# A change to a kernel

A Trainium2 kernel in raw Bass. Each change is traced through the code before it is run; then its result is given, and at the end why.

## The inputs

From the reference program:

~~~python
D_MODEL = 1024
BATCH = 1
SEQ = 512
DEPTH = 2
DEC_BATCH = 8
DEC_SEQ = 8
PAST_LEN = 2048
PAGE_SIZE = 128
N_EVEN = (DEPTH + 1) // 2
N_ODD = DEPTH // 2
ALPHA = (2 * DEPTH) ** 0.25
BETA = (8 * DEPTH) ** -0.25
LN_EPS = 1e-5
RMS_EPS = 1e-6
F32 = jnp.float32
A_WIDTH = D_MODEL // 2
POOL_WINDOWS = (2, 4, 8, 16)
A_GROUPS = len(POOL_WINDOWS)
A_GROUP_DIM = A_WIDTH // A_GROUPS
POOL_BUF = max(POOL_WINDOWS) - 1
B_WIDTH = D_MODEL // 2
B_HEADS = 4
B_HEAD_DIM = B_WIDTH // B_HEADS
CHUNK = 128
EVEN_IN = A_WIDTH + 2 * B_WIDTH
C_WIDTH = D_MODEL // 2
C_HEAD_DIM = 64
C_HEADS = C_WIDTH // C_HEAD_DIM
C_DECAY_LORA = 64
C_ICLR_LORA = 64
C_GATE_LORA = 128
C_COLS = 3 * C_WIDTH + C_DECAY_LORA + C_ICLR_LORA + C_GATE_LORA
RWKV_GN_EPS = 64e-5
D_HEADS = 8
D_NOPE = 64
D_ROPE = 32
D_VDIM = 64
Q_LORA = 256
KV_LORA = 128
D_WIDTH = D_HEADS * D_VDIM
D_COLS = Q_LORA + KV_LORA + D_ROPE
ODD_IN = C_COLS + D_COLS
MLA_SCALE = (D_NOPE + D_ROPE) ** -0.5
ROPE_BASE = 10000.0
~~~

The reference program's inputs, by name, type and shape:

~~~text
x_prompt: float32 [1, 512, 1024]
x_sample: float32 [8, 8, 1024]
state_pool_buf: float32 [1, 8, 15, 512]
state_rwkv: float32 [1, 8, 8, 64, 64]
state_shift: float32 [1, 8, 1, 1792]
cache_ckv: float32 [1, 160, 128, 128]
cache_kpe: float32 [1, 160, 128, 32]
page_table: int32 [8, 16]
ln_g: float32 [2, 2, 1024]
ln_b: float32 [2, 2, 1024]
w_in_even: float32 [1, 1024, 1536]
pool_w: float32 [1, 4, 128, 128]
pool_scale: float32 [1, 512]
sgu_ln_g: float32 [1, 512]
sgu_ln_b: float32 [1, 512]
sgu_w: float32 [1, 4, 128, 128]
sgu_b: float32 [1, 4, 128]
w_out_even: float32 [1, 1024, 1024]
w_in_odd: float32 [1, 1024, 2208]
rwkv_mu: float32 [1, 1792]
rwkv_w0: float32 [1, 512]
rwkv_w2: float32 [1, 64, 512]
rwkv_a0: float32 [1, 512]
rwkv_a2: float32 [1, 64, 512]
rwkv_g2: float32 [1, 128, 512]
rwkv_kk: float32 [1, 512]
rwkv_ka: float32 [1, 512]
rwkv_rk: float32 [1, 512]
rwkv_gn_g: float32 [1, 512]
rwkv_gn_b: float32 [1, 512]
mla_gq: float32 [1, 256]
mla_gkv: float32 [1, 128]
mla_wuq: float32 [1, 256, 768]
mla_wuk: float32 [1, 8, 128, 64]
mla_wuv: float32 [1, 8, 128, 64]
w_out_odd: float32 [1, 1024, 1024]
w_router: float32 [1024, 16]
router_bias: float32 [16]
w_gate: float32 [2, 16, 1024, 256]
w_up: float32 [2, 16, 1024, 256]
w_down: float32 [2, 16, 256, 1024]
~~~

## The kernel

This version passes the check below. Parts that the changes do not touch are left out, as marked.

~~~python
from contextlib import ExitStack
import numpy as np
import concourse.bass as bass
from concourse import mybir
ALU = mybir.AluOpType
ACT = mybir.ActivationFunctionType
AX = mybir.AxisListType
F32 = mybir.dt.float32
P = 128
D_MODEL = 1024
KC = D_MODEL // P
SEQ = 512
DEC_B, DEC_T = 8, 8
NS = DEC_B * DEC_T
T = SEQ + NS
ROWS = [P] * (SEQ // P) + [NS]
NT = len(ROWS)
# ... lines 18 to 33 left out
HD = 64
# ... lines 35 to 38 left out
N_EXP, EPG, NG = 16, 4, 4
# ... lines 40 to 44 left out
BIG = 1e30
SLOT = 2048
NSLOT = 5
def constant_table():
# ... lines 49 to 66 left out
    put("future", np.where(t <= i, 0.0, BIG))
# ... lines 68 to 92 left out
    put("unseen", np.where(seen, 0.0, BIG).reshape(P, -1))
# ... lines 94 to 97 left out
    put("iota", np.tile(np.arange(N_EXP) - float(N_EXP), (P, 1)))
# ... lines 99 to 127 left out
    before = lambda *names: [(name, t - 1, 0) for name in names] if t > 0 else []
    after = lambda *names: halves(t + 1, *names)
# ... lines 130 to 137 left out
    before = lambda *names: [(name, t - 1, 0) for name in names]
# ... lines 139 to 174 left out
FRONT = [("o", 0), ("p", 0), ("o", 1), ("mT", 0), ("p", 1), ("rt", 0), ("o", 2), ("mT", 1), ("p", 2), ("rt", 1),
         ("o", 3), ("mT", 2), ("p", 3), ("rt", 2), ("o", 4), ("p", 4), ("mT", 3), ("pos", 0), ("rt", 3),
         ("mT", 4), ("rt", 4), ("pos", 1)]
EARLY = [("o", 0), ("p", 0), ("o", 1), ("p", 1)]
FRONTS = [FRONT, [("mT", 0), ("o", 2), ("rt", 0)] + FRONT[FRONT.index(("mT", 1)):]]
assert sorted(EARLY + FRONTS[1]) == sorted(FRONT)
BATCHES = [(0, 3), (3, NT)]
C_ORDER = [12, 13, 4, 5, 6, 7, 0, 1, 2, 3, 8, 9, 10, 11]
PREPARE_JOBS = {"c": 2, "decay": 1, "iclr": 2, "norm": 2, "dT": 1, "bonus": 2, "cum": 1}
PREPARE = ([("c", 0), ("rms", 0), ("c", 1), ("ranks", 0), ("rope", 0), ("c", 2), ("iclr", 0), ("iclr", 1), ("decay", 0),
            ("latents", 0), ("c", 3), ("iclr", 2), ("iclr", 3), ("decay", 1), ("decay", 2), ("dT", 0), ("dT", 1), ("dT", 2),
            ("c", 4), ("dT", 3), ("dT", 4), ("decay", 3), ("decay", 4), ("key", 0), ("c", 5), ("key", 1), ("c", 6),
            ("norm", 0), ("key", 2), ("c", 7), ("norm", 1), ("key", 3), ("c", 8), ("norm", 2), ("bon", 0), ("bon", 1),
# ... lines 188 to 191 left out
for layer in range(LAYERS):
# ... lines 193 to 218 left out
def job(name, i=0):
    first, n = JOBS[name]
    assert 0 <= i < n, (name, i)
    return first + i
# ... lines 223 to 238 left out
BLOCKS = []
FIRST_EXPERT_BLOCK = []
BLOCK_AT = {}
def block(key, last_job):
    BLOCK_AT[key] = len(BLOCKS)
    BLOCKS.append((key, last_job))
# ... lines 245 to 248 left out
for layer in range(LAYERS):
    if layer == 1:
        for i, n in enumerate((7, 8, 6, 2, 3, 0, 1, 4, 5)):
            block(("oin", n), job(f"c{C_ORDER.index(2 * n + 1)}", 1) if n < 7 else job(f"dtok{NT - 1}"))
            if i % 3 == 2:
                for _ in range(2):
                    block(("scratch", f"{i}{_}"), None)
# ... lines 256 to 266 left out
LOADED = [n for n, (key, _) in enumerate(BLOCKS) if key[0] != "scratch"]
# ... lines 268 to 279 left out
def pack(spec, width, parts):
    out = np.zeros((P, width), np.float32)
# ... lines 282 to 285 left out
def lay_out(i):
    f = lambda name: np.asarray(i[name])
    rep = lambda a: np.broadcast_to(a.reshape(1, -1), (P, a.size))
# ... lines 289 to 368 left out
def program(nc, A, outs):
    ctx = ExitStack()
    with ctx:
# ... lines 372 to 386 left out
        work = sb("work", WORK)
# ... lines 388 to 436 left out
        logits_ready = sem("logits_ready")
        scores_ready = sem("scores_ready")
# ... lines 439 to 485 left out
        def bank(n, *shape):
            b = banks[n % NBANK]
            if not shape:
                return b[:, :]
            m = int(np.prod(shape))
            names = "abcd"[:len(shape)]
            v = b[:, 0:m]
            if len(shape) > 1:
                v = v.rearrange(f"p ({' '.join(names)}) -> p {' '.join(names)}", **dict(zip(names, shape)))
            return v
# ... lines 496 to 500 left out
        def take(eng, n):
            eng.wait_ge(filled[n % NBANK], n // NBANK + 1)
        def give(ins, n):
            ins.then_inc(emptied[n % NBANK], 1)
        def landed(eng, first, count):
            for n in range(max(first, first + count - NBANK), first + count):
                eng.wait_ge(emptied[n % NBANK], n // NBANK + 1)
# ... lines 508 to 526 left out
        def weights(pe, key):
            n = BLOCK_AT[key]
# ... lines 529 to 533 left out
            def step(ins):
                count[0] += 1
                ins.then_inc(s, 1)
                eng.wait_ge(s, count[0])
# ... lines 538 to 573 left out
        for _ in range(8):
# ... lines 575 to 578 left out
        score, biased, t0, t1, sel, gates, logit, both = g_
# ... lines 580 to 582 left out
        gs, gt, gm = (view(work, o + NT * NG * i, NT, NG) for i in range(3))
        o += 3 * NT * NG
        s1 = view(work, o, NT)
# ... lines 586 to 669 left out
        BG, KG = ([heads(2) for _ in range(2)] for _ in range(2))
        m_ = {k: heads() for k in ("M2", "N4", "M4", "XB", "W", "U", "V", "Q")}
        m_["A"], m_["GV"], m_["N2"], m_["XA"] = AG[:, 0], AG[:, 1], NX[:, 0], NX[:, 1]
        of_tile = [{k: heads() for k in ("Nd", "No", "Md", "G2")} for _ in range(2)]
# ... lines 674 to 679 left out
        E, FT, diag = (by_chunk(heads()) for _ in range(3))
# ... lines 681 to 743 left out
        def _(sp):
# ... lines 745 to 757 left out
            while n < len(BLOCKS):
                key = BLOCKS[n][0]
# ... lines 760 to 766 left out
                if key == ("scratch", 0):
# ... lines 768 to 779 left out
                if key[0] in ("w_gu", "w_down") and n - NSLOT >= FIRST_EXPERT_BLOCK[key[1]]:
                    layer = key[1]
# ... lines 782 to 808 left out
        def _(pool):
            def ln_params(k):
                pool.dma_start(lnp[:, :], A["ln"][k].partition_broadcast(P)).then_inc(ln_loaded, 16)
            def pool_mixture(layer):
                pool.wait_ge(rows_cleared, 16)
                pool.wait_ge(early_rows, layer + 1)
                for tile in range(NT):
                    if tile == BATCHES[1][0]:
# ... lines 817 to 835 left out
            def recurrence():
                pool.wait_ge(scaled_ready, 2 * NT)
                for tile in range(NT):
                    r = ROWS[tile]
                    d = of_tile[tile % 2]
                    for half in range(2):
                        one = c("ident64", r).unsqueeze(1).broadcast_to([r, 4, HD])
                        landed(pool, rec("bA", tile, half), 1)
                        pool.tensor_tensor(d["XA"][0:r, half], one, d["Nd"][0:r, half], ALU.subtract).then_inc(x0_ready, 1)
                    take(pool, rec("kA", tile, 1))
                    for a in (beta, kappa):
                        if tile < SAMPLE:
                            at = a[:, :, tok(tile)].rearrange("p j (c t) -> p j c t", c=2)
                            by = dec[:, :, 2 * tile:2 * tile + 2].unsqueeze(3).broadcast_to([P, 4, 2, CH])
                        else:
                            at = a[:, :, tok(tile)].rearrange("p j (b t) -> p j b t", b=DEC_B)
                            by = decS.unsqueeze(3).broadcast_to([P, 4, DEC_B, DEC_T])
                        pool.tensor_tensor(at, at, by, ALU.mult).then_inc(decayed, 1)
                    if tile < SAMPLE:
                        if tile > 0:
                            landed(pool, rec("EQ", tile - 1, 0), 2)
                        one = c("ident64").unsqueeze(1).unsqueeze(1).broadcast_to([P, 4, 2, HD])
                        by = dec[:, :, 2 * tile:2 * tile + 2].unsqueeze(3).broadcast_to([P, 4, 2, HD])
                        pool.tensor_tensor(diag, one, by, ALU.mult).then_inc(diag_ready, 1)
                    else:
# ... lines 861 to 867 left out
                        by = decS.unsqueeze(3).broadcast_to([P, 4, DEC_B, HD])
# ... lines 869 to 893 left out
            pool.dma_start(xrows[0:N_EXP * P].rearrange("(e p) d -> p e d", p=P), zero.unsqueeze(1).broadcast_to([P, N_EXP, D_MODEL]))\
# ... lines 895 to 918 left out
            kpe_of = kpeT[64:96, 0:SEQ].unsqueeze(1).broadcast_to([D_ROPE, 4, SEQ])
# ... lines 920 to 950 left out
        def _(pe):
# ... lines 952 to 969 left out
            def mixture(layer):
                L = f"{layer}."
                def router_logits(tile):
                    n = job(f"{L}rt{tile}")
# ... lines 974 to 981 left out
                def rows_before(batch):
                    n = job(f"{L}pos{batch}")
                    pos = bank(n, 3, N_EXP)
                    pe.wait_ge(counted, 2 * layer + batch + 1)
                    claim(pe, n)
                    at = work[:, both_at + N_EXP * 3 * batch:both_at + N_EXP * 3 * batch + 3 * N_EXP]
# ... lines 988 to 990 left out
                for kind, at in FRONTS[layer]:
# ... lines 992 to 999 left out
                    elif kind == "rt":
# ... lines 1001 to 1434 left out
            def attention(name, at):
# ... lines 1436 to 1513 left out
                    for b in range(DEC_B):
                        i = pe.matmul(bank(n, 4, NS)[rows[b % 2], b // 2, :], qlatS[:, b].rearrange("p h t -> p (h t)"),
                                      ckvT[:, SEQ:T], start=True, stop=True)
                    done(i, n)
                    claim(pe, n + 1)
                    for b in range(DEC_B):
                        i = pe.matmul(bank(n + 1, 4, NS)[rows[b % 2], b // 2, :], qpeS[0:32, b].rearrange("p h t -> p (h t)"),
                                      kpeT[0:32, SEQ:T], start=True, stop=True, tile_position=(0, HD * (b % 2)))
                    done(i, n + 1)
                elif name == "Sb":
                    for b in (2 * at, 2 * at + 1):
                        pe.wait_ge(keys_loaded[b % NPGB], 16 * (b // NPGB + 1))
                    for half in range(2):
                        for g in (2 * half, 2 * half + 1):
                            claim(pe, n + g)
                            for s, b in enumerate((2 * at, 2 * at + 1)):
                                pe.matmul(bank(n + g)[rows[s], :], qlatS[:, b].rearrange("p h t -> p (h t)"),
                                          kt[b % NPGB][:, 4 * g:4 * g + 4, :], start=True, stop=False)
                        for g in (2 * half, 2 * half + 1):
                            of = slice(32 * g, 32 * g + 32)
                            for s, b in enumerate((2 * at, 2 * at + 1)):
                                i = pe.matmul(bank(n + g)[rows[s], :], qpeS[of, b].rearrange("p h t -> p (h t)"),
                                              kr[b % NPGB][of, :], start=False, stop=True, tile_position=(32 * g, HD * s))
                            done(i, n + g)
                elif name == "Tb":
                    before = job(f"Sb{at}")
                    landed(pe, before, 4)
                    for g in range(5):
                        claim(pe, n + g)
                        for k in range(4 if g < 4 else 0):
                            i = pe.transpose(bank(n + g, 4, P)[:, k, :], sS[:, g, P * k:P * k + P], ident)
                        if g == 4:
                            i = pe.transpose(bank(n + g)[0:NS, 0:P], sOwn, ident)
                        done(i, n + g)
                elif name == "Ob":
                    landed(pe, job(f"Tb{at}"), 5)
                    for b in (2 * at, 2 * at + 1):
                        pe.wait_ge(values_loaded[b % NPGB], 16 * (b // NPGB + 1))
                    claim(pe, n)
                    for k in range(NPG):
                        for s, b in enumerate((2 * at, 2 * at + 1)):
                            pe.matmul(bank(n)[rows[s], 0:P], pTs[:, k, rows[s]], kv[b % NPGB][:, k, :],
                                      start=(k == 0), stop=False)
                    for s in range(2):
                        i = pe.matmul(bank(n)[rows[s], 0:P], pTo[0:NS, rows[s]], ckv[0:NS, NT - 1, :], start=False, stop=True)
                    done(i, n)
                elif name == "oT":
                    landed(pe, job(f"Ob{at}"), 1)
                    claim(pe, n)
                    done(pe.transpose(bank(n)[:, 0:P], oS, ident), n)
                elif name == "1.o":
                    for u in range(N_UNIT if at == 0 else 0):
                        landed(pe, job(f"O{u}"), 1)
                    half_output(1, 0, at)
                elif name == "1.p":
                    half_output(1, 1, at)
                elif name == "ydS":
                    for k in range(DEC_B // 2):
                        landed(pe, job(f"oT{k}"), 1)
                    claim(pe, n)
                    for h in range(NH):
                        i = pe.matmul(bank(n)[rows[h % 2], NS * (h // 2):NS * (h // 2) + NS], wuv[:, HD * h:HD * h + HD],
                                      oTs[:, h].rearrange("p b t -> p (b t)"), start=True, stop=True)
                    done(i, n)
                else:
                    assert False, name
            if LAYERS > 1:
                odd()
                mixture(1)
        @block.scalar
        def _(act):
            step = stepper(act, act_step)
            def copy_xT(name, tile):
                for g in range(2):
                    n = job(name, g)
                    take(act, n)
                    give(act.copy(xT[:, 4 * g:4 * g + 4, tok(tile)], bank(n, 4, P)[:, :, 0:ROWS[tile]]), n)
            def norm(k, tile):
                r = ROWS[tile]
                act.wait_ge(ln_var, NT * k + tile + 1)
# ... lines 1594 to 1601 stand in the diff
                    if (layer, tile) != (1, 0):
                        norm(2 * layer, tile)
                    if tile == 3:
                        router_scores(layer, 0)
                    copy_xT(f"{L}mT{tile}", tile)
                router_scores(layer, 1)
                act.wait_ge(ln_done, (2 * layer + 1) * NT)
                for tile in range(NT):
                    r = ROWS[tile]
                    act.activation(acc[0:r, tile, :], x[0:r, tile, :], ACT.Copy, scale=ALPHA).then_inc(acc_and_gates, 1)
                flag = is_crowded(act, layer)
                with act.If(flag > 0):
                    act.wait_ge(scattered[layer], 32 * NT)
                    for e in range(N_EXP):
                        for m in range(2):
                            for s, (a, nn) in enumerate(SPLITS):
                                n = job(f"{L}e{e}", 4 * m + 2 * s)
                                take(act, n)
                                give(act.activation(hg[:, e % 2, m, a:a + nn], bank(n)[:, 0:nn], ACT.Silu), n)
                    if layer == LAYERS - 1:
                        for tile in range(NT):
                            norm(2 * layer + 1, tile)
                with act.Else():
                    def load_rows(e):
                        act.dma_start(xg[:, e % NXG, :], xrows[P * e:P * e + P, :]).then_inc(xg_loaded[layer][e % NXG], 16)
                    def store_rows(e):
                        landed(act, ejob(layer, e, "D0"), 2)
                        act.dma_start(yrows[P * e:P * e + P, :], yS[:, e % NYS, :]).then_inc(y_stored[layer][e % NYS], 16)
                    act.wait_ge(scattered[layer], 32 * NT)
                    for e in range(NXG):
                        load_rows(e)
                    if layer == LAYERS - 1:
                        act.wait_ge(acc_and_gates, NT * LAYERS)
                        for tile in range(1, NT):
                            r = ROWS[tile]
                            for k in range(2):
                                act.activation(gate_matrix[0:r, tile - 1, k, 0:r], ident[0:r, 0:r], ACT.Copy,
                                               scale=gate2[0:r, tile, k:k + 1]).then_inc(acc_and_gates, 1)
                    for e in range(-1, N_EXP + 1):
                        if e + 1 < N_EXP:
                            n = ejob(layer, e + 1, "T0")
                            take(act, n)
                            give(act.copy(xgT[:, (e + 1) % 2, 0:4, :], bank(n, 4, P)), n)
                        if e > 0:
                            n = ejob(layer, e - 1, "HT")
                            take(act, n)
                            give(act.copy(hTS[:, (e - 1) % 2, :, :], bank(n, 2, P)), n)
                        if 0 <= e < N_EXP:
                            n = ejob(layer, e, "GU")
                            take(act, n)
                            if e > 0:
                                landed(act, ejob(layer, e - 1, "GU"), 1)
                            act.activation(hgS, bank(n)[:, 0:D_EXP], ACT.Silu).then_inc(silu_done[layer], 1)
                            if e + NXG < N_EXP:
                                take(act, ejob(layer, e, "T1"))
                                load_rows(e + NXG)
                            if e > 1:
                                store_rows(e - 2)
                        if e > 0:
                            n = ejob(layer, e - 1, "D0")
                            if e == N_EXP:
                                store_rows(N_EXP - 2)
                            if e - 1 >= NYS:
                                act.wait_ge(y_stored[layer][(e - 1) % NYS], 16 * ((e - 1) // NYS))
                            take(act, n)
                            give(act.copy(yS[:, (e - 1) % NYS, 0:512], bank(n)), n)
                    store_rows(N_EXP - 1)
                    if layer == LAYERS - 1:
                        for tile in range(NT):
                            norm(2 * layer + 1, tile)
            def gate(m):
                for s, (a, nn) in enumerate(HALVES):
                    n = au_job(m, s)
                    take(act, n)
                    give(act.activation(uT[:, m - 4, a:a + nn], bank(n)[:, 0:nn], ACT.Gelu), n)
            def pool_group(g):
                for s, (a, nn) in enumerate(SPLITS):
                    n = job(f"pool{g}", s)
                    take(act, n)
                    give(act.activation(cat[:, g, a:a + nn], bank(n)[:, 0:nn], ACT.Copy, scale=pscale[:, g:g + 1]), n)
# ... lines 1682 to 1714 left out
            def prepare(name, at):
# ... lines 1716 to 1729 left out
                elif name == "decay":
                    r = ROWS[at]
                    landed(act, n, 1)
                    act.activation(ld[at][0:r, :], ld[at][0:r, :], ACT.Sigmoid).then_inc(ld_ready, 1)
                elif name == "iclr":
                    for s, (a, nn) in enumerate(SPLITS):
                        take(act, n + s)
                        give(act.activation(beta[:, at, a:a + nn], bank(n + s)[:, 0:nn], ACT.Sigmoid, bias=a0[:, at:at + 1]),
# ... lines 1738 to 1748 left out
                elif name == "cum":
# ... lines 1750 to 1752 left out
                    if i == 0:
                        act.activation(xs[:, 13, :], xs[:, 13, :], ACT.Sigmoid).then_inc(act_step, 1)
# ... lines 1755 to 1853 left out
                    for g in range(4):
                        give(act.activation(sS[:, g, :], bank(n + g), ACT.Exp, scale=-1.0, bias=peakS,
                                            accum_out=sum5[:, g:g + 1]), n + g)
                elif name == "Tb":
                    if at > 0:
                        take(act, job(f"Ob{at - 1}"))
                    for g in (0, 2, 4):
                        take(act, n + g)
                        if g < 4:
                            give(act.copy(pTs[:, 4 * g:4 * g + 4, :], bank(n + g, 4, P)), n + g)
                        else:
                            give(act.copy(pTo[0:NS], bank(n + g)[0:NS, 0:P]), n + g)
                elif name == "scale":
                    norm(2, at)
                elif name == "oT":
                    take(act, n)
                    for s in range(2):
                        i = act.copy(oTs[:, :, 2 * at + s, :], ofpair(n)[:, s])
                    give(i, n)
            if LAYERS > 1:
                odd()
                mixture(1)
        @block.vector
        def _(dve):
            step = stepper(dve, dve_step)
            def row_stats(k, tile):
                r = ROWS[tile]
                for half in range(2):
                    i = dve.bn_stats(bn6[0:r, tile, half, :], acc[0:r, tile, 512 * half:512 * half + 512])
                step(i)
                step(dve.bn_aggr(mv[0:r, tile, :], bn6[0:r, tile, :, :]))
                dve.tensor_scalar(rstd[0:r, tile:tile + 1], mv[0:r, tile, 1:2], LN_EPS, None, ALU.add).then_inc(ln_var, 1)
            def sum_stats(tile):
                r = ROWS[tile]
                for half in range(2):
                    n = sum_job(tile, half)
                    take(dve, n)
                    i = dve.bn_stats(bn6[0:r, tile, half, :], bank(n)[0:r, :])
                step(i)
                step(dve.bn_aggr(mv[0:r, tile, :], bn6[0:r, tile, :, :]))
                dve.tensor_scalar(rstd[0:r, tile:tile + 1], mv[0:r, tile, 1:2], LN_EPS, None, ALU.add).then_inc(ln_var, 1)
            def center(k, tile):
                r = ROWS[tile]
                dve.wait_ge(ln_loaded, 16 * (k + 1))
                step(dve.scalar_tensor_tensor(x[0:r, tile, :], acc[0:r, tile, :], mv[0:r, tile, 0:1], lnp[0:r, 0:D_MODEL],
                                              ALU.subtract, ALU.mult))
            def center_sum(tile):
                r = ROWS[tile]
                dve.wait_ge(ln_loaded, 16 * 2 * LAYERS)
                for half in range(2):
                    cols = slice(512 * half, 512 * half + 512)
                    i = dve.scalar_tensor_tensor(x[0:r, tile, cols], bank(sum_job(tile, half))[0:r, :], mv[0:r, tile, 0:1],
                                                 lnp[0:r, cols], ALU.subtract, ALU.mult)
                step(i)
            def affine(k, tile):
                r = ROWS[tile]
                one = slice(tile, tile + 1)
                dve.wait_ge(ln_std, NT * k + tile + 1)
                step(dve.reciprocal(rstd[0:r, one], rstd[0:r, one]))
                for half, ready in enumerate((ln_left, ln_done)):
                    cols = slice(512 * half, 512 * half + 512)
                    dve.scalar_tensor_tensor(x[0:r, tile, cols], x[0:r, tile, cols], rstd[0:r, one],
                                             lnp[0:r, D_MODEL + 512 * half:D_MODEL + 512 * half + 512],
                                             ALU.mult, ALU.add).then_inc(ready, 1)
            def add_output(layer, half, tile):
                r = ROWS[tile]
                n = job(f"{layer}.{'op'[half]}{tile}")
                take(dve, n)
                cols = slice(512 * half, 512 * half + 512)
                give(dve.scalar_tensor_tensor(acc[0:r, tile, cols], x[0:r, tile, cols], ALPHA, bank(n)[0:r, :],
                                              ALU.mult, ALU.add), n)
            def norm_output(layer, tile):
                k = 2 * layer
                if (layer, tile) == (1, 0):
                    return
                for half in range(2):
                    if layer == 0 or ("op"[half], tile) not in EARLY:
                        add_output(layer, half, tile)
                for half in range(2):
                    landed(dve, job(f"{layer}.{'op'[half]}{tile}"), 1)
# ... lines 1934 to 1953 stand in the diff
            def route(layer, batch):
                a, b = BATCHES[batch]
                nt = b - a
# ... lines 1957 to 1965 stand in the diff
                both_of = of(t1)[:, :, 0:2 * NG]
                dve.tensor_tensor(hi, pair[:, :, :, 0], pair[:, :, :, 1], ALU.max)
                step(dve.tensor_tensor(both_of, pair[:, :, :, 0], pair[:, :, :, 1], ALU.add))
                hi2 = hi.rearrange("p t (g q) -> p t g q", q=2)
                sum2 = both_of.rearrange("p t (g q) -> p t g q", q=2)
# ... lines 1971 to 1979 stand in the diff
                dve.tensor_tensor(of(both), of(sel), of(t1), ALU.add).then_inc(sel_ready, 1)
                dve.wait_ge(sel_ready, 2 * layer + batch + 1)
                if batch == 0:
                    dve.tensor_copy(earlier[:, 1, :], both[:, 0, :])
                    dve.tensor_tensor(earlier[:, 2, :], both[:, 0, :], both[:, 1, :], ALU.add).then_inc(counted, 1)
                else:
                    dve.tensor_tensor(earlier[:, 1, :], earlier[:, 0, :], both[:, 3, :], ALU.add)
                    dve.tensor_tensor(earlier[NS:P, 2, :], earlier[NS:P, 0, :], both[NS:P, 3, :], ALU.add)
                    step(dve.tensor_tensor(earlier[0:NS, 2, :], earlier[0:NS, 0, :], both[0:NS, 3, :], ALU.add))
                    dve.tensor_tensor(earlier[0:NS, 2, :], earlier[0:NS, 2, :], both[0:NS, 4, :], ALU.add).then_inc(counted, 1)
                step(dve.tensor_tensor(of(gates), of(both), of(score), ALU.mult))
                step(dve.tensor_reduce(s2[:, a:b], of(gates), AX.X, ALU.add))
                step(dve.reciprocal(s2[:, a:b], s2[:, a:b]))
                step(dve.tensor_tensor(of(gates), of(gates), s2[:, a:b].unsqueeze(2).broadcast_to([P, nt, N_EXP]), ALU.mult))
            def assign(layer, batch):
                a, b = BATCHES[batch]
                nt = b - a
                of = lambda v: v[:, a:b]
                n = job(f"{layer}.pos{batch}")
                take(dve, n)
                pos = bank(n, 3, N_EXP)
                base = c("rowbase")
                if batch == 0:
                    give(dve.tensor_tensor(of(t0), pos, base.unsqueeze(1).broadcast_to([P, nt, N_EXP]), ALU.add), n)
                else:
                    dve.tensor_tensor(t0[:, 3], pos[:, 0], base, ALU.add)
                    dve.tensor_tensor(t0[0:NS, 4], pos[0:NS, 1], base[0:NS], ALU.add)
                    give(dve.tensor_reduce(s1[:, 0:1], pos[:, 2], AX.X, ALU.max), n)
                landed(dve, n, 1)
                for k, one in enumerate((sel, t1)):
                    dve.tensor_tensor(of(biased), of(one), of(t0), ALU.mult)
                    step(dve.tensor_tensor(of(one), of(one), of(gates), ALU.mult))
                    dve.tensor_reduce(row[:, a:b, k], of(biased), AX.X, ALU.add)
                    step(dve.tensor_reduce(gate2[:, a:b, k], of(one), AX.X, ALU.add))
                i = dve.tensor_copy(rowi[:, 2 * a:2 * b], row[:, a:b].rearrange("p t k -> p (t k)"))
                if batch == 0:
                    i.then_inc(early_rows, 1)
                    step(dve.tensor_tensor(earlier[:, 0, :], earlier[:, 2, :], both[:, 2, :], ALU.add))
                else:
                    step(dve.tensor_scalar(s1[:, 0:1], s1[:, 0:1], float(P), None, ALU.is_gt))
                    dve.tensor_copy(crowded[0:1, 0:1], s1[0:1, 0:1]).then_inc(rows_ready, 1)
            def mixture(layer):
# ... lines 2022 to 2028 stand in the diff
                norm_output(layer, 2)
                copy_logits(layer, 1)
                norm_output(layer, 3)
# ... lines 2032 to 2040 stand in the diff
                flag = is_crowded(dve, layer)
                steps_before = step.count[0]
                with dve.If(flag > 0):
                    for e in range(N_EXP):
                        for m in range(2):
                            for s, (a, nn) in enumerate(SPLITS):
                                n = job(f"{L}e{e}", 4 * m + 2 * s)
                                landed(dve, n, 1)
                                take(dve, n + 1)
                                give(dve.tensor_tensor(hT[:, e % 2, m, a:a + nn], hg[:, e % 2, m, a:a + nn],
                                                       bank(n + 1)[:, 0:nn], ALU.mult), n + 1)
                        for half in range(2):
                            for tile in range(NT):
                                r = ROWS[tile]
                                n = job(f"{L}e{e}", 8 + NT * half + tile)
                                take(dve, n)
                                cols = slice(512 * half, 512 * half + 512)
                                give(dve.scalar_tensor_tensor(acc[0:r, tile, cols], bank(n)[0:r, :], gates[0:r, tile, e:e + 1],
                                                              acc[0:r, tile, cols], ALU.mult, ALU.add), n)
                    landed_all(dve, f"{L}e{N_EXP - 1}")
                    dve.sem_inc(combined, 2 * NT)
                    for tile in range(NT):
                        row_stats(2 * layer + 1, tile)
                        center(2 * layer + 1, tile)
                        affine(2 * layer + 1, tile)
                steps_after = step.count[0]
                step.count[0] = steps_before
                with dve.Else():
                    for e in range(-1, N_EXP + 1):
                        if e + 1 < N_EXP:
                            n = ejob(layer, e + 1, "T1")
                            take(dve, n)
                            give(dve.tensor_copy(xgT[:, (e + 1) % 2, 4:8, :], bank(n, 4, P)), n)
                        if 0 <= e < N_EXP:
                            n = ejob(layer, e, "GU")
                            dve.wait_ge(silu_done[layer], e + 1)
                            give(dve.tensor_tensor(hS[:, e % 2, :], hgS, bank(n)[:, D_EXP:], ALU.mult), n)
                        if e > 0:
                            n = ejob(layer, e - 1, "D1")
                            if e - 1 >= NYS:
                                dve.wait_ge(y_stored[layer][(e - 1) % NYS], 16 * ((e - 1) // NYS))
                            take(dve, n)
                            give(dve.tensor_copy(yS[:, (e - 1) % NYS, 512:], bank(n)), n)
                    landed(dve, ejob(layer, N_EXP - 1, "D1") - NBANK + 1, NBANK)
                    if layer < LAYERS - 1:
                        skipped = (N_EXP * (8 + 2 * NT) - N_EXP * len(SPARSE)) // NBANK
                        for b in range(NBANK):
                            dve.sem_inc(filled[b], skipped)
                            dve.sem_inc(emptied[b], skipped)
                    for s in range(NSLOT):
                        first = FIRST_EXPERT_BLOCK[layer]
                        dve.sem_inc(slot_loaded[s], 16 * sum(1 for j in range(NSLOT, 3 * N_EXP) if (first + j) % NSLOT == s))
                    def add_row(tile, k):
                        r = ROWS[tile]
                        if k == 0:
                            dve.wait_ge(gathered[layer][tile], 32)
                        dve.scalar_tensor_tensor(acc[0:r, tile, :], yg[0:r, tile, k, :], gate2[0:r, tile, k:k + 1],
                                                 acc[0:r, tile, :], ALU.mult, ALU.add).then_inc(combined, 1)
                        dve.wait_ge(combined, 2 * NT * layer + 2 * tile + k + 1)
                    for tile in range(NT):
                        if layer < LAYERS - 1 or tile == 0:
                            add_row(tile, 0)
                            add_row(tile, 1)
                            row_stats(2 * layer + 1, tile)
                            center(2 * layer + 1, tile)
                        else:
                            sum_stats(tile)
                            center_sum(tile)
                        affine(2 * layer + 1, tile)
                assert step.count[0] == steps_after
            dve.memset(aP[:, :, 0:16], 0.0)
            dve.memset(stat[:, :], 0.0)
            dve.memset(vmv, 0.0)
            dve.memset(zero, 0.0)
            step(dve.memset(acc_t[:, :], 0.0))
            dve.memset(aS[:, :, :, 0:1], 0.0).then_inc(cleared, 1)
            dve.wait_ge(buf_loaded, 16)
            dve.wait_ge(cleared, 1)
            dve.tensor_copy(aS[:, :, :, 0:POOL_BUF], bufT).then_inc(buf_in_place, 1)
            dve.wait_ge(buf_in_place, 1)
# ... lines 2121 to 2130 left out
            def pool_windows(g):
                w = WINDOWS[g]
                landed(dve, au_job(g, 0), 2)
                for s, (src, tmp) in enumerate(((aP, sumP), (aS, sumS))):
                    cur = src[:, g]
                    own = cur
                    width = cur.shape[-1]
                    for lev in range(g + 1):
# ... lines 2139 to 2141 left out
                        if s == 0:
                            step(dve.tensor_tensor(new[:, lo:], cur[:, lo:], cur[:, lo - sh:width - sh], ALU.add))
                        else:
                            step(dve.tensor_tensor(new[:, :, lo:], cur[:, :, lo:], cur[:, :, lo - sh:width - sh], ALU.add))
# ... lines 2146 to 2183 left out
            step(dve.tensor_tensor(WT, WT, c("triu").unsqueeze(1).broadcast_to([P, HB, P]), ALU.mult))
            dve.tensor_tensor(WTs[0:NS], WTs[0:NS], c("triu", NS)[:, 0:NS].unsqueeze(1).broadcast_to([NS, HB, NS]),
# ... lines 2186 to 2223 left out
            def prepare(name, at, begin, tail):
# ... lines 2225 to 2284 left out
                elif name == "key":
# ... lines 2286 to 2326 left out
            def recurrence(name, tile, half):
                r, prompt = ROWS[tile], tile < SAMPLE
                d = of_tile[tile % 2]
                mask = lambda k: c(("m" if prompt else "s") + k, r).unsqueeze(1).broadcast_to([r, 4, HD])
# ... lines 2331 to 2412 left out
                elif name == "select":
                    landed(dve, rec("tokV", tile), 1)
                    landed(dve, rec("pt", tile), 1)
                    own = c("ofbatch").unsqueeze(2).broadcast_to([P, DEC_B, HD])
                    for h in range(NH):
                        dve.tensor_tensor(own_of[h], pv[:, h % 2, h // 2, :].unsqueeze(1).broadcast_to([P, DEC_B, HD]), own,
# ... lines 2419 to 2426 left out
            def attention(name, at):
# ... lines 2428 to 2451 left out
                elif name == "S":
                    for hh in range(2):
                        w = 2 * (at % 2) + hh
                        first = BIG
# ... lines 2456 to 2539 left out
~~~

## The check

Each version is built for the chip and then run in the instruction-level simulator with its race detector on. The run must end, and the outputs must be finite and agree with the reference within bounds. A version can fail by a data race, a semaphore race, a deadlock, NaN or inf, wrong values, a read of memory that it has not written, or a refusal by the build. The simulator fills memory that was never written with NaN and refuses most reads of bytes that still belong to an earlier tile. The race detector takes semaphore waits and drains, with what follows from them, as order. Queue order serves between TensorE's matmuls and transposes, except in the row-tile case below; on another engine it does not order a compute instruction's write after an earlier compute instruction's read, whatever the distance. It also counts as data races, when nothing orders them, two engines on one PSUM bank and 32-partition quadrant, reads included; two matmuls from different row tiles of one tiling mode into one bank and quadrant; and two Pool instructions in which different Q7 cores both read or both write the same 16 partitions, the cores being counted from each operand's start partition. A wait on an engine's compute instruction covers its earlier compute instructions. Most reads of SBUF or PSUM bytes last written under another tensor's name are refused, padding included.

## Change 1, to the kernel above

~~~diff
--- before.py
+++ after.py
@@ -1594,8 +1594,15 @@
                 act.activation(rstd[0:r, tile:tile + 1], rstd[0:r, tile:tile + 1], ACT.Sqrt).then_inc(ln_std, 1)
             def router_scores(layer, batch):
                 a, b = BATCHES[batch]
-                act.wait_ge(logits_ready, 2 * layer + batch + 1)
-                act.activation(score[:, a:b, :], logit[:, a:b, :], ACT.Sigmoid).then_inc(scores_ready, 1)
+                if batch == 0:
+                    act.wait_ge(logits_ready, layer + 1)
+                    act.activation(score[:, a:b, :], logit[:, a:b, :], ACT.Sigmoid).then_inc(scores_ready, 1)
+                else:
+                    for tile in range(a, b):
+                        r = ROWS[tile]
+                        n = job(f"{layer}.rt{tile}")
+                        take(act, n)
+                        give(act.activation(score[0:r, tile, :], bank(n)[0:r, 0:N_EXP], ACT.Sigmoid), n)
             def mixture(layer):
                 L = f"{layer}."
                 for tile in range(NT):
@@ -1934,20 +1941,20 @@
                 row_stats(k, tile)
                 center(k, tile)
                 affine(k, tile)
-            def first_of(out, key, top, a, b, width):
+            def first_of(out, key, top, a, b, width, op=ALU.is_equal):
                 nt = b - a
                 step(dve.tensor_reduce(top, key, AX.X, ALU.max))
                 step(dve.tensor_tensor(out, key, top.unsqueeze(2).broadcast_to([P, nt, width]), ALU.is_equal))
                 iota = c("iota")[:, 0:width].unsqueeze(1).broadcast_to([P, nt, width])
                 step(dve.tensor_tensor(out, out, iota, ALU.mult))
                 step(dve.tensor_reduce(top, out, AX.X, ALU.min))
-                step(dve.tensor_tensor(out, iota, top.unsqueeze(2).broadcast_to([P, nt, width]), ALU.is_equal))
+                step(dve.tensor_tensor(out, iota, top.unsqueeze(2).broadcast_to([P, nt, width]), op))
             def copy_logits(layer, tile):
                 r = ROWS[tile]
                 n = job(f"{layer}.rt{tile}")
                 take(dve, n)
                 give(dve.tensor_copy(logit[0:r, tile, :], bank(n)[0:r, 0:N_EXP]), n)
-                if tile + 1 in (b for _, b in BATCHES):
+                if tile + 1 == BATCHES[0][1]:
                     landed(dve, n, 1)
                     step(dve.memset(s2[:, 0:1], 0.0))
                     dve.memset(s2[:, 0:1], 0.0).then_inc(logits_ready, 1)
@@ -1957,9 +1964,12 @@
                 of = lambda v: v[:, a:b]
                 wide = lambda v: v.unsqueeze(3).broadcast_to([P, nt, NG, EPG])
                 v4 = lambda v: v[:, a:b].rearrange("p t (g e) -> p t g e", g=NG)
-                dve.wait_ge(scores_ready, 2 * layer + batch + 1)
                 if batch == 0:
+                    dve.wait_ge(scores_ready, layer + 1)
                     dve.wait_ge(router_loaded, 32)
+                else:
+                    for tile in range(a, b):
+                        landed(dve, job(f"{layer}.rt{tile}"), 1)
                 step(dve.tensor_tensor(of(biased), of(score), rbias.unsqueeze(1).broadcast_to([P, nt, N_EXP]), ALU.add))
                 pair = of(biased).rearrange("p t (q e) -> p t q e", e=2)
                 hi = of(t0)[:, :, 0:2 * NG]
@@ -1971,9 +1981,12 @@
                 dve.tensor_tensor(of(gs), hi2[:, :, :, 0], hi2[:, :, :, 1], ALU.add)
                 step(dve.tensor_tensor(of(gt), sum2[:, :, :, 0], sum2[:, :, :, 1], ALU.max))
                 step(dve.tensor_tensor(of(gs), of(gs), of(gt), ALU.max))
-                first_of(of(gm), of(gs), s1[:, a:b], a, b, NG)
-                step(dve.tensor_scalar(of(gt), of(gm), 2 * BIG, -BIG, ALU.mult, ALU.add))
-                step(dve.tensor_tensor(v4(t0), v4(biased), wide(of(gt)), ALU.min))
+                first_of(of(gm), of(gs), s1[:, a:b], a, b, NG, ALU.not_equal)
+                for t in range(a, b):
+                    one = lambda v: v[:, t].rearrange("p (g e) -> p g e", g=NG)
+                    i = dve.scalar_tensor_tensor(one(t0), gm[:, t].unsqueeze(2).broadcast_to([P, NG, EPG]), -BIG, one(biased),
+                                                 ALU.mult, ALU.add)
+                step(i)
                 first_of(of(sel), of(t0), s1[:, a:b], a, b, N_EXP)
                 step(dve.scalar_tensor_tensor(of(t0), of(sel), -2 * BIG, of(t0), ALU.mult, ALU.add))
                 first_of(of(t1), of(t0), s1[:, a:b], a, b, N_EXP)
@@ -2022,7 +2035,8 @@
                 L = f"{layer}."
                 dve.memset(nobody, 0.0)
                 dve.memset(earlier[:, 0, :], 0.0)
-                step(dve.memset(logit[:, NT - 1, :], 0.0))
+                dve.memset(t0[:, NT - 1, :], 0.0)
+                step(dve.memset(score[:, NT - 1, :], 0.0))
                 norm_output(layer, 0)
                 norm_output(layer, 1)
                 copy_logits(layer, 0)
@@ -2032,9 +2046,7 @@
                 copy_logits(layer, 2)
                 route(layer, 0)
                 norm_output(layer, 4)
-                copy_logits(layer, 3)
                 assign(layer, 0)
-                copy_logits(layer, 4)
                 route(layer, 1)
                 assign(layer, 1)
                 dve.wait_ge(acc_and_gates, NT * (layer + 1))
~~~

### Trace

1. The diff, hunk by hunk.
   - `router_scores`: batch 0 keeps the sigmoid from `logit`, with `logits_ready` now at `layer + 1`. Batch 1 takes banks rt3 and rt4 on ScalarE, writes `score[0:r, tile, :]` and gives the banks back.
   - `first_of`: gains `op`, used only in its last comparison.
   - `copy_logits`: signals `logits_ready` only for tile 2.
   - `route`: batch 0 waits `scores_ready >= layer + 1`; batch 1 waits for rt3 and rt4 to be emptied.
   - `route`: the group mask becomes `not_equal` plus one `scalar_tensor_tensor` per tile into `t0`; a `tensor_scalar` on `gt` and a `min` go.
   - `mixture` on VectorE: the zeroing of `logit[:, NT - 1, :]` becomes zeroing of `t0[:, NT - 1, :]` and `score[:, NT - 1, :]`.
   - `mixture`: `copy_logits` for tiles 3 and 4 go.

2. Semaphore counts. `BATCHES[0][1]` is 3, so `if tile + 1 == BATCHES[0][1]` holds for tile 2 only. `logits_ready` rises once per layer: to 1 in layer 0, to 2 in layer 1. ScalarE waits for 1 and 2. `scores_ready` likewise rises once per layer, and VectorE waits for 1 and 2. Old counts of 2 per layer went with both sides. The counts agree.

3. Does the handover of rt3 and rt4 stay balanced? Formerly VectorE did `take` and `give` on each; now ScalarE does `take(act, n)` and `give(...)`, one increment of `emptied[n % NBANK]` per job as before. VectorE runs `landed(dve, job(...), 1)`, which waits `emptied[n % NBANK] >= n // NBANK + 1`. That value arrives with ScalarE's give, so VectorE reads `score` after the activation has finished. A later job of the same bank must be claimed after this give, so no other increment can meet the wait first. Order and count close here.

4. Could the later emptying of rt3 stop TensorE? ScalarE empties rt3 only after `copy_xT` of mT4. The front order ends pos0, rt3, mT4, rt4, pos1. Between rt3 and ScalarE's take stand the two mT4 jobs, which are the next two jobs and do not need rt3's bank in a rotation this long. ScalarE's `norm(…, 4)` needs VectorE's `norm_output(layer, 4)`, which follows `route(layer, 0)`; that needs scores of batch 0, issued by ScalarE at tile 3 before its copy of mT3. pos0 is emptied by `assign(layer, 0)`, which needs nothing of batch 1. pos1 waits for `counted` from `route(layer, 1)`, after rt3 and rt4. The chain has no cycle.

5. Is ScalarE's write of `score[0:64, 4, :]` ordered after VectorE's zeroing? `step(dve.memset(score[:, NT - 1, :], 0.0))` waits for its own completion before `norm_output`. ScalarE's `norm` for tile 4 waits on `ln_var`, incremented by VectorE afterwards, and comes before `router_scores(layer, 1)`. In layer 1 the tile-0 exception leaves tiles 1 to 4 with this wait. Earlier reads of `score` in layer 0 are under `step`. No race. The `t0` zeroing stands before the stepped one, so the same wait covers it.

6. The operands. An activation from PSUM to SBUF, fp32, 16 columns from partition 0, is legal for ScalarE. The new `scalar_tensor_tensor` has [P, 4, 4] views: `gm[:, t]` broadcast over 4 members, immediate -BIG, `one(biased)`. All are SBUF operands of equal shape.

7. Does the mask keep its meaning? With `not_equal`, `gm` is 0 for the first best group and 1 for the other three. Then `t0` is 0 * -1e30 + biased = biased in the best group, and -1e30 + biased = -1e30 in fp32 elsewhere. The old form gave min(biased, 1e30) and min(biased, -1e30): the same. The writes go to separate tiles; only the last is stepped, and a wait on one covers the earlier ones. `hi` lived in `t0`, but its readers are stepped before. For batch 0 t runs 0, 1, 2, for batch 1 it runs 3, 4.

8. What do rows 64 to 127 of tile 4 now hold? Tile 4 has r = 64, so ScalarE writes only `score[0:64, 4, :]`. The padding rows keep the memset, 0.0. Before, `logit` was 0.0 there and the sigmoid ran over all 128 rows, giving 0.5. The bytes are written, so no unwritten read occurs at `of(score)`; the value has changed from 0.5 to 0.

9. Does anything depend on that value? Adding `rbias` gives finite `biased`, and selection is finite. Then, for batch 1 over all 128 partitions:
   `dve.tensor_tensor(of(gates), of(both), of(score), ALU.mult)` gives, in padding rows, (1 or 0) * 0 = 0 for all 16 experts.
   `dve.tensor_reduce(s2[:, a:b], of(gates), AX.X, ALU.add)` gives 0.
   `dve.reciprocal(s2[:, a:b], s2[:, a:b])` gives 1 / 0 = inf.
   `dve.tensor_tensor(of(gates), of(gates), s2...)` gives 0 * inf = NaN.
   In the earlier version the sum was 0.5 + 0.5 = 1, the reciprocal 1, gates 0.5. Nothing in `route` restricts these four lines to `0:NS` for tile 4, and none adds an epsilon.

10. How far does it spread? In `assign`, `of(one) * of(gates)` makes NaN in the padding rows, and the reduction puts it into `gate2[64:128, 4, :]`. The row numbers come from `one * t0`, computed before the gates are multiplied in, so `row` stays finite. Printed users read `gate2[0:r, ...]` and `gates[0:r, ...]`, with r = 64. The printed final results therefore do not pick it up, but the inf and NaN are produced by instructions on every run, in layer 0 already, whatever the schedule. The check names NaN or inf as its own failure.

11. Remaining places. The `t0` memset is overwritten in full by `route` of batch 1 and hurts nothing. `logit` tiles 3 and 4 are not written, and no printed line reads them now: the batch 0 activation covers 0:3 only.

12. Weighing. Order, counts, bank handover and mask arithmetic close. The one fault is certain on every schedule: a zero sum of scores in 64 padding rows of tile 4 goes into a reciprocal. The forecast is inf at `dve.reciprocal`, then NaN in `gates`, reported in layer 0's second route. The residual doubt is that these values remain in padding rows, so a check that looked only at outputs would let them by.

Verdict before the run: it produces NaN or inf (chance of passing: 13 in 100).

### Result

The version produced NaN or inf.

~~~text
NonfiniteError: work has 1024 nonfinite elements, 25%
~~~

## Trying a fix

Step 9 found it: score 0 in the padding rows ends in 0 * inf. The message's 1024 nonfinite elements of `work` are 64 padding rows times 16 experts of `s2[:, a:b]` as broadcast in the `gates` product, 25% of batch 1's 128 * 2 * 16 = 4096. The cleared rows need a nonzero score.

~~~diff
--- before.py
+++ after.py
@@ -2037,5 +2037,5 @@
                 dve.memset(earlier[:, 0, :], 0.0)
                 dve.memset(t0[:, NT - 1, :], 0.0)
-                step(dve.memset(score[:, NT - 1, :], 0.0))
+                step(dve.memset(score[:, NT - 1, :], 0.5))
                 norm_output(layer, 0)
                 norm_output(layer, 1)
~~~

The padding rows again hold sigmoid(0) = 0.5, so two distinct chosen experts sum to 1, the reciprocal is 1 and their gates are 0.5, as before the change. Rows 0 to 63 are overwritten by ScalarE. No count, wait or space changes. The remaining risk is a fault later than layer 0's second route, such as an ordering slip around the banks of rt3 and rt4, though steps 3 to 5 hold. Chance of passing: 92 in 100.

The patched version passed the check.

The pass confirms that a nonzero score in the padding rows is enough under this check; the patched version was not run on a chip. The patch cures the zero divisor. It changes one constant, adds no wait and gives up no part of the change. The pass also fits the ordering of the rt3 and rt4 handover in steps 3 to 5. The `t0` fill beside it stays, though `route` overwrites it.

## Why change 1 failed

The rule that decides the case is the code's arithmetic plus the check's ban on NaN or inf: `route(layer, 1)` works on all 128 partitions, so the padding rows must hold scores whose two picks have a nonzero sum. The original kernel has the same four lines. Its protection was the sigmoid over all rows of a zeroed `logit`.

On a chip the printed readers of `gate2` and `gates` outside the routing stop at `0:r`, and `row` is formed before the gates are multiplied in, so only the checker objects (not run).

The trace in hindsight. Step 9 decided it, on step 8's observation that the padding rows had changed from 0.5 to 0. The forecast in step 12 put inf at `dve.reciprocal` first; the report fits the read of `s2[:, a:b]` in the `gates` product, where it is broadcast over 16 experts, and nothing printed explains why the reciprocal was not named. Step 4 rested on left-out lines for its bank distance, as neither `NBANK` nor the job numbering is printed. The result settles step 12's doubt whether padding rows count. The patched version keeps the ScalarE handover and the `not_equal` mask, so those were not at fault under this check.

To carry over. When a change moves a fill from before a nonlinear function to after it, compute the value that the padding rows now hold and follow it through every full-partition sum and reciprocal.
